# A change to a kernel

A Trainium2 kernel in raw Bass. Each change is traced through the code before it is run; then its result is given, and at the end why.

## The inputs

From the reference program:

~~~python
D_MODEL = 2048
BATCH = 1
SEQ = 256
DEPTH = 1
DEC_BATCH = 8
DEC_SEQ = 8
PAST_LEN = 256
PAGE_SIZE = 128
F32 = jnp.float32
N_META = 16
RMS_EPS = 1e-6
M_H = 4
M_DK = 128
M_DV = 256
M_CHUNK = 64
F_BIAS_INIT = 3.0
A_H = 8
A_DH = 128
IDX_H = 16
IDX_D = 64
TOPK_MAX = 256
Q_BLOCK = 128
REL_BUCKETS = 32
REL_MAX_DIST = 128
PEER_H = 8
PEER_DQ = 256
N_KEYS = 128
N_EXPERTS = N_KEYS * N_KEYS
PEER_TOPK = 16
PEER_BLOCK = 128
IN_SPLITS = (M_H * M_DK, M_H * M_DK, M_H * M_DV, M_H * M_DV, M_H, M_H,
             A_H * A_DH, A_H * A_DH, A_H * A_DH, IDX_H * IDX_D, IDX_D, IDX_H)
P_IN = sum(IN_SPLITS)
MIX = M_H * M_DV + A_H * A_DH
kernel_name = 'mlstm_dsa_peer_hybrid_step'
_drawn_inputs = setup_inputs
def setup_inputs(seed: int = 0) -> dict:
    key = jax.random.key(seed)
    ks = jax.random.split(key, 24)
    n_pages = PAST_LEN // PAGE_SIZE
    n_used = DEC_BATCH * n_pages
    n_pool = n_used + max(1, n_used // 4)
    def nrm(k, shape, s):
        return jax.random.normal(k, shape, F32) * s
    page_table = jax.random.permutation(ks[8], n_pool)[:n_used].reshape(DEC_BATCH, n_pages).astype(jnp.int32)
    return {
        'x_prompt': nrm(ks[0], (BATCH, SEQ, D_MODEL), 1.0),
        'x_sample': nrm(ks[1], (DEC_BATCH, DEC_SEQ, D_MODEL), 1.0),
        'cache_k': nrm(ks[2], (DEPTH, n_pool, PAGE_SIZE, A_H, A_DH), 1.0),
        'cache_v': nrm(ks[3], (DEPTH, n_pool, PAGE_SIZE, A_H, A_DH), 1.0),
        'cache_kidx': nrm(ks[4], (DEPTH, n_pool, PAGE_SIZE, IDX_D), 1.0),
        'state_C': nrm(ks[5], (DEPTH, DEC_BATCH, M_H, M_DK, M_DV), 0.1),
        'state_n': nrm(ks[6], (DEPTH, DEC_BATCH, M_H, M_DK), 0.1),
        'state_m': nrm(ks[7], (DEPTH, DEC_BATCH, M_H), 1.0),
        'page_table': page_table,
        'meta_tokens': nrm(ks[9], (N_META, D_MODEL), 1.0),
        'rel_bias': nrm(ks[10], (REL_BUCKETS, A_H), 0.5),
        'final_norm_g': 1.0 + nrm(ks[11], (D_MODEL,), 0.02),
        'norm1_g': 1.0 + nrm(ks[12], (DEPTH, D_MODEL), 0.02),
        'w_in': nrm(ks[13], (DEPTH, D_MODEL, P_IN), D_MODEL ** -0.5),
        'b_i': nrm(ks[14], (DEPTH, M_H), 0.1),
        'b_f': F_BIAS_INIT + nrm(ks[15], (DEPTH, M_H), 0.1),
        'mh_norm_g': 1.0 + nrm(ks[16], (DEPTH, M_H * M_DV), 0.02),
        'w_out': nrm(ks[17], (DEPTH, MIX, D_MODEL), MIX ** -0.5),
        'norm2_g': 1.0 + nrm(ks[18], (DEPTH, D_MODEL), 0.02),
        'peer_wq': nrm(ks[19], (DEPTH, D_MODEL, PEER_H * PEER_DQ), D_MODEL ** -0.5),
        'peer_k1': nrm(ks[20], (DEPTH, PEER_H, N_KEYS, PEER_DQ // 2), (PEER_DQ // 2) ** -0.5),
        'peer_k2': nrm(ks[21], (DEPTH, PEER_H, N_KEYS, PEER_DQ // 2), (PEER_DQ // 2) ** -0.5),
        'peer_u': nrm(ks[22], (DEPTH, N_EXPERTS, D_MODEL), D_MODEL ** -0.5),
        'peer_v': nrm(ks[23], (DEPTH, N_EXPERTS, D_MODEL), PEER_H ** -0.5),
    }
def setup_inputs(seed=0):
    import zlib
    import numpy as np
    out = dict(_drawn_inputs(seed))
    spreads = {}
    factors = {'final_norm_g': 8.423, 'b_f': 8.0, 'mh_norm_g': 3.107, 'norm2_g': 3.274}
    for name, (base, spread) in spreads.items():
        noise = np.random.default_rng([zlib.crc32(name.encode()), seed]).standard_normal(out[name].shape)
        drawn = base * np.exp(spread * noise) if base else spread * noise
        out[name] = __import__('jax').numpy.asarray(drawn.astype(out[name].dtype))
    for name, factor in factors.items():
        out[name] = (out[name] * factor).astype(out[name].dtype)
    return out
~~~

## The kernel

This version passes the check below. Parts that the changes do not touch are left out, as marked.

~~~python
from contextlib import ExitStack
import numpy as np
import concourse.bass as bass
from concourse import mybir
ALU = mybir.AluOpType
ACT = mybir.ActivationFunctionType
F32 = mybir.dt.float32
I32 = mybir.dt.int32
U32 = mybir.dt.uint32
FR = mybir.dt.float32r
AX_X = mybir.AxisListType.X
P = 128
D = 2048
KC = D // P
META, SEQ, SB, ST = 16, 256, 8, 8
TP = META + SEQ
TS = SB * ST
T = TP + TS
N = SEQ + TS
MH, DK, DV = 4, 128, 256
AH, DH = 8, 128
IH, ID = 16, 64
TOPK_P = 64
PAST, PAGE = 256, 128
TOPK_S = (PAST + ST) // 4
KS = PAST + ST
NK = 128
PH, PK = 8, 16
BUCKETS = 32
EPS = 1e-6
NEG = -1.0e30
GONE = -3.0e38
C_MQ, C_MK, C_MV, C_MO = 0, 512, 1024, 2048
C_IG, C_FG = 3072, 3076
C_AQ, C_AK, C_AV, C_IQ, C_IK, C_IW = 3080, 4104, 5128, 6152, 7176, 7240
J_MQ, J_MK, J_MV, J_MO, J_AQ, J_AK, J_AV, J_IQ = 0, 4, 8, 16, 24, 32, 40, 48
NJ = 56
NAT = [(0, 128), (128, 128), (256, 16), (TP, TS)]
XTILES = [(0, 128), (128, 128), (256, 80)]
NTILES = [(0, 128), (128, 128), (256, 64)]
BTW = 400
RW = 528
NU, NV, ND = 6, 6, 8
LAG = 20
HB = 16
LD = 256
SMALL_LOADS = 11
def bucket_of(rel):
    rel = np.maximum(rel, 0)
    half = BUCKETS // 2
    nf = np.maximum(rel, 1).astype(np.float32)
    scale = np.float32(np.log(128 / half))
    large = half + (np.log(nf / np.float32(half)).astype(np.float32) / scale * np.float32(BUCKETS - half)).astype(np.int32)
    return np.where(rel < half, rel, np.minimum(large, BUCKETS - 1))
def constants():
    p = np.arange(P)
    out = {}
    out["ident"] = np.eye(P)
    out["ones"] = np.ones((P, P))
    out["iota"] = np.tile(np.arange(P), (P, 1))
    s = np.arange(TP)
    out["causal_p"] = np.stack([np.where(s[None] <= META + 128 * i + p[:, None], 0, NEG) for i in range(2)], 1).reshape(P, -1)
    t = META + np.arange(SEQ)
    out["decay_p"] = np.stack([np.where(c + p[:, None] <= t[None], 0, NEG) for c, _ in NAT[:3]], 1).reshape(P, -1)
    r = np.arange(TS)
    same = r[:, None] // ST == r[None] // ST
    out["decay_s"] = np.where(same & (r[:, None] <= r[None]), 0, NEG)
    ks = np.arange(KS)
    out["causal_s"] = np.where(ks[None] <= PAST + (r % ST)[:, None], 0, NEG)
    out["head_row"] = (np.arange(MH)[:, None, None] == np.arange(MH)[None, :, None]).repeat(P, 2).reshape(MH, -1)
    out["spread_h"] = np.arange(IH)[:, None] == (p // ST)[None]
    out["same_t"] = (p % ST)[:, None] == np.tile(np.arange(ST), SB)[None]
    ht = np.arange(AH * ST)
    out["pick_b"] = ((r // ST)[:, None, None] == np.arange(SB)[None, :, None]) & ((r % ST)[:, None, None] == (ht % ST)[None, None])
    out["pick_b"] = out["pick_b"].reshape(TS, -1)
    out["flip"] = np.eye(P)[::-1]
    out["flip_t"] = np.kron(np.eye(AH), np.eye(ST)[::-1])
    out["bucket_hot"] = np.arange(BUCKETS)[:, None] == bucket_of(271 - np.arange(RW))[None]
    at, packed, col = {}, [], 0
    for name, a in out.items():
        at[name] = (col, a.shape)
        packed.append(np.pad(a.astype(np.float32), ((0, P - a.shape[0]), (0, 0))))
        col += a.shape[1]
    return at, np.concatenate(packed, 1)
def plan_jobs():
    jobs = []
    for i in range(3):
        jobs += [("x", i, q) for q in range(KC // 4)]
    jobs += [("gcols",), ("norm1",)]
    jobs += [("gate", 0), ("gate", 1), ("ik",), ("iw",), ("natki",)]
    jobs += [("nat", i, q) for i in range(4) for q in range(7)]
    jobs += [("cols",), ("wcol",), ("n0",), ("bias", 0), ("bias", 1)]
    for h in range(MH):
        jobs += [("mR", h)] + [("mS", h, j) for j in range(3)]
        jobs += [("mN", h, 0), ("mN", h, 1), ("mC", h)]
        jobs += [("mT", h, 0), ("mT", h, 1)]
# ... lines 97 to 120 left out
def build(nc, a, o, consts, const_at):
    JOB = plan_jobs()
    ctx = ExitStack()
    base = 16512
    def at(name, offset, shape, dt=F32):
        return nc.alloc_sbuf_tensor_at(name, shape, dt, offset=base + offset, align_bytes=4)
    def sem(name):
        return ctx.enter_context(nc.semaphore(name))
    U_DR, V_DR = a["peer_u"][0], a["peer_v"][0]
    ROUNDS = [PH * PK, PH * PK, PH * PK // 2]
    FIRST = [0, PH * PK, 2 * PH * PK]
    TOTAL = sum(ROUNDS)
    COLS = [P, P, TS]
    def tail_sync(sp, out, load_weights):
# ... lines 135 to 141 left out
        g = a["final_norm_g"]
        sp.dma_start(gf[:], bass.AP(tensor=g.tensor, offset=g.offset, ap=[[0, P], [1, D]])).then_inc(S["gf_in"], 16)
        for t, (c, w) in enumerate(NTILES):
            sp.wait_ge(S["y_done"], t + 1)
# ... lines 146 to 196 left out
    def tail_scalar(act, link, square_all, root, loop_copy):
        for q in range(4):
            b = take(act, ("k12", q))
            give(nc.scalar.copy(kT12[:, 4 * q:4 * q + 4, :], b[:].rearrange("p (n w) -> p n w", n=4)), ("k12", q))
        act.wait_ge(S["proj_lo"], 2 + 2 * 18)
        act.wait_ge(S["proj_hi"], 2 + 2 * 18)
        square_all(1, h1T, squares2, lambda c: None)
        root(("norm2",), 1, N)
        for k in range(KC):
            act.wait_ge(S["x2_done"], k + 1)
            nc.scalar.copy(x2h[:, k, :], x2[:, k, 0:N]).then_inc(S["x2h_done"], 1)
        loop_copy(3, qqT[:, :, 0:N])
        for i in range(3):
            for q in range(4):
                b = take(act, ("pS", i, q))
                give(nc.scalar.copy(sc[i][:, 4 * q:4 * q + 4, :], b[:].rearrange("p (n w) -> p n w", n=4)), ("pS", i, q))
        for i in range(3):
            for q in range(4):
                b = take(act, ("x2n", i, q))
                give(nc.scalar.copy(x2n[i][:, 512 * q:512 * q + 512], b[:]), ("x2n", i, q))
        def gate_exp(i):
            act.wait_ge(S["best_done"], i + 1)
            nc.scalar.activation(gate[i][:], gate[i][:], ACT.Exp).then_inc(S["gate_exp"], 1)
        def row_scale(t):
            acc, w = bank[4 * (t % 2):4 * (t % 2) + 4], COLS[t]
            act.wait_ge(S["acc_done"], FIRST[t] + ROUNDS[t])
            for d in range(4):
                ins = nc.scalar.activation(ynat[t][0:w, 512 * d:512 * d + 512], acc[d][0:w, :], ACT.Square, accum_out=ssq[0:w, d:d + 1])
            ins.then_inc(S["sums_sq"], 1)
            act.wait_ge(S["sums_ms"], t + 1)
            nc.scalar.activation(ssq[0:w, 0:1], ssq[0:w, 0:1], ACT.Sqrt).then_inc(S["sums_rms"], 1)
        gate_exp(0)
        for t in range(3):
            for h in range(ROUNDS[t] // HB):
                batch = FIRST[t] // HB + h
                cols = slice(HB * h, HB * h + HB)
                act.wait_ge(S["dot_done"], HB * (batch + 1))
                nc.scalar.activation(dots[t % 2][:, cols], dots[t % 2][:, cols], ACT.Gelu).then_inc(S["gelu_done"], 1)
                if t == 0 and h in (1, 4):
                    gate_exp(1 if h == 1 else 2)
                if t and h == 1:
                    row_scale(t - 1)
                act.wait_ge(S["coef_done"], batch + 1)
                for j in range(HB * h, HB * h + HB):
                    r = FIRST[t] + j
                    if r >= ND:
                        act.wait_ge(S["acc_done"], r - ND + 1)
                    src = ident if t < 2 else ident2[:]
                    nc.scalar.activation(diag[r % ND][:, 0:COLS[t]], src, ACT.Copy, scale=coef[t % 2][:, j:j + 1]).then_inc(S["diag_done"], 1)
        row_scale(2)
# ... lines 247 to 266 left out
    def tail_vector(dve, link, mean, loop_copy):
# ... lines 268 to 292 left out
        def candidates(i, k):
            if k % 4 == 0:
                evacuated(dve, ("pS", i, k // 4))
            for r in range(2):
                top = best[:, k, 8 * r:8 * r + 8]
                link(nc.vector.max(top, sc[i][:, k, :]))
                link(nc.vector.max_index(besti[:, k, 8 * r:8 * r + 8], top, sc[i][:, k, :]))
                if r == 0:
                    link(nc.vector.match_replace(sc[i][:, k, :], top, sc[i][:, k, :], GONE))
        def pair_sums(i):
            evacuated(dve, ("pS", 2, 3))
            cview = cand[:].rearrange("p h (k j) -> p h k j", k=PK)
            link(nc.vector.tensor_tensor(cview, rows4(side(best, 0)), cols4(side(best, 1)), ALU.add))
            link(nc.vector.tensor_copy(bestf[:], besti[:]))
        def best_pairs(i, h):
            for r in range(2):
                top = sums[:, h, 8 * r:8 * r + 8]
                link(nc.vector.max(top, cand[:, h, :]))
                link(nc.vector.max_index(pair[:, h, 8 * r:8 * r + 8], top, cand[:, h, :]))
                if r == 0:
                    link(nc.vector.match_replace(cand[:, h, :], top, cand[:, h, :], GONE))
        def places(i):
            nc.vector.tensor_tensor(gate[i][:], sums[:], sums[:, :, 0:1].to_broadcast([P, PH, PK]), ALU.subtract).then_inc(S["best_done"], 1)
            link(nc.vector.tensor_scalar(place[:, 0], pair[:], 4, None, ALU.logical_shift_right))
            link(nc.vector.tensor_scalar(place[:, 1], pair[:], 15, None, ALU.bitwise_and))
            link(nc.vector.tensor_copy(placef[:], place[:]))
        def key_of(n):
            link(nc.vector.tensor_tensor(equal[:], rows4(placef[:, n]), cols4(iota[:, 0:PK].rearrange("p (h k) -> p h k", h=1).to_broadcast([P, PH, PK])), ALU.is_equal))
            link(nc.vector.tensor_tensor(equal[:], equal[:], cols4(side(bestf, n)), ALU.mult))
            link(nc.vector.tensor_reduce(slot[:, n, :].rearrange("p (h k) -> p h k", h=PH), equal[:], AX_X, ALU.add))
# ... lines 323 to 336 left out
        def topk_step(i, u):
            if u < 2 * PH:
                candidates(i, u)
            elif u == 2 * PH:
                pair_sums(i)
            elif u <= 3 * PH:
                best_pairs(i, u - 2 * PH - 1)
            elif u == 3 * PH + 1:
                places(i)
            elif u <= 3 * PH + 3:
                key_of(u - 3 * PH - 2)
        STEPS = 3 * PH + 4
# ... lines 349 to 353 left out
        def coefficients(batch):
            t = 0 if batch < FIRST[1] // HB else 1 if batch < FIRST[2] // HB else 2
            h = batch - FIRST[t] // HB
            cols = slice(HB * h, HB * h + HB)
            weight = gate[t][:].rearrange("p h k -> p (h k)") if t < 2 else gate2[:]
            dve.wait_ge(S["gelu_done"], batch + 1)
            nc.vector.tensor_tensor(coef[t % 2][:, cols], dots[t % 2][:, cols], weight[:, cols], ALU.mult).then_inc(S["coef_done"], 1)
        def row_out(t):
            acc, w = bank[4 * (t % 2):4 * (t % 2) + 4], COLS[t]
            dve.wait_ge(S["sums_sq"], t + 1)
            link(nc.vector.tensor_reduce(gsum[0:w, 0:1], ssq[0:w, 0:4], AX_X, ALU.add))
            nc.vector.tensor_scalar(ssq[0:w, 0:1], gsum[0:w, 0:1], 1.0 / D, EPS, ALU.mult, ALU.add).then_inc(S["sums_ms"], 1)
            dve.wait_ge(S["sums_rms"], t + 1)
            link(nc.vector.reciprocal(gsum[0:w, 1:2], ssq[0:w, 0:1]))
# ... lines 368 to 396 left out
    with ctx:
# ... lines 398 to 402 left out
        small = 7232
        xT = at("xT", 8192, [P, KC, T])
        h1T = xT[:, :, META:T]
        PR = 29696
        CH = T * 4
        projT = at("projT", PR, [P, NJ, T])
        xnat = at("xnat", PR, [P, 3, D])
        WR = PR + NJ * CH
        wring = [at(f"wring{s}", WR + s * 16384, [P, KC, LD]) for s in range(2)]
        xnT = at("xnT", WR + 33024, [P, KC, T])
        mixT = at("mixT", WR + 33024, [P, KC, N])
        NR = WR + 33024 + KC * CH
        mv_nat = at("mv_nat", NR, [P, 4, MH, DV + 1])
        av_nat = at("av_nat", NR + 16448, [P, 4, AH * DH])
        mk_nat = at("mk_nat", NR + 32832, [P, 4, MH * DK])
        squares = [at(f"squares{s}", NR + s * CH, [P, T]) for s in range(2)]
        gate_w = at("gate_w", NR, [P, KC, 8])
        idx_w = at("idx_w", 2048, [P, KC, ID + IH])
        grow = at("grow", NR + 2 * CH + 5632, [56, P])
        WH3 = 187136
        xnh = at("xnh", NR + 512, [P, KC, T], FR)
        xnl = at("xnl", WR + 33024, [P, KC, T], FR)
        wh = {n: [at(f"wh{n}_{s}", o_ + 8192 * s, [P, KC, P], FR) for s in range(2)]
              for n, o_ in ((0, NR + 22016), (3, WH3))}
        wh[1] = wh[0]
        wl = [at(f"wl{s}", WR + s * 16384, [P, KC, LD], FR) for s in range(2)]
        CS = NR + 41024
        c1 = at("c1", CS, [P, const_at["bucket_hot"][0] - NC0])
        def const(name):
            c, shape = const_at[name]
            return c1[0:shape[0], c - NC0:c - NC0 + shape[1]]
# ... lines 434 to 438 left out
        mrow = at("mrow", rows + 3 * CH, [MH, T])
        li = at("li", rows + 4 * CH, [MH, T])
# ... lines 441 to 444 left out
        iwT = at("iwT", rows + 9 * CH, [IH, T])
# ... lines 446 to 453 left out
        bi = at("bi", small, [MH, 1])
        bf = at("bf", small + 4, [MH, 1])
# ... lines 456 to 462 left out
        ML = PR + J_MV * CH
# ... lines 464 to 468 left out
        AV = PR + J_AV * CH
        qz = at("qz", AV, [P, SB * (TS + ST)])
        kwz = at("kwz", AV + 2304, [TS, SB, DK])
        MX = WR + 33024
# ... lines 473 to 485 left out
        SI = PR + 16384
# ... lines 487 to 496 left out
        SW = NR + 16448
# ... lines 498 to 514 left out
        TK = 132096
# ... lines 516 to 522 left out
        QD = WR + 33024
# ... lines 524 to 528 left out
        gate = [at(f"gate{n}", 3584 + 512 * n, [P, PH, PK]) for n in range(3)]
# ... lines 530 to 540 left out
        bank = [ctx.enter_context(nc.psum_tensor(f"bank{i}", [P, 512], F32)) for i in range(8)]
        rb_dram = nc.dram_tensor("rb_dram", (AH, RW), F32).ap()
        bank_free = [sem(f"bank_free{i}") for i in range(8)]
        mm_ready = sem("mm_ready")
        S = {n: sem(n) for n in (
            "const_in", "ki_sent", "v_sent", "m_sent", "nsa_done", "attn_done", "small_in", "x_in",
            "gatew_in", "bhot_in", "bt_in", "act_step", "vec_step", "square", "square_used",
            "rnorm_sqrt", "rnorm_done", "xn_done", "xnh_done", "xnl_done", "w_hi", "w_lo", "w_in0", "w_in1",
            "proj_mm", "proj_lo", "proj_hi", "gates", "gates_ln", "rows_done", "rows_exp", "ones_set",
            "decay_done", "kw_done", "hn", "ssq", "rms", "cout_sent", "c_in0", "c_in1", "c_sent0", "c_sent1",
            "qz_zero", "kwz_done", "natk_sent0", "natk_sent1", "out_sent", "row_sent", "relu_used", "logit_done",
            "exp_done", "prob_done", "iqz_zero", "iqz_done", "kin_in0", "kin_in1", "wz_done", "keepS_done",
            "qpad_zero", "qpad_done", "k_in0", "k_in1", "v_in0", "v_in1", "logitS_done", "expS_done", "probS_done",
# ... lines 554 to 557 left out
        v_in = [sem(f"v_in_{n}") for n in range(NV)]
        def take(eng, key):
            eng.wait_ge(mm_ready, JOB[key] + 1)
            return bank[JOB[key] % 8]
        def give(ins, key):
            return ins.then_inc(bank_free[JOB[key] % 8], 1)
        def evacuated(eng, key):
            eng.wait_ge(bank_free[JOB[key] % 8], JOB[key] // 8 + 1)
        def banks_idle(eng, key, which=range(8)):
            for b in which:
                n = (JOB[key] - b) // 8 + 1
                if n > 0:
                    eng.wait_ge(bank_free[b], n)
# ... lines 571 to 576 left out
        scale_i = float(ID) ** -0.5 * float(IH) ** -0.5
# ... lines 578 to 580 left out
        def _(sp):
            def out(dst, src):
                outs_sent[0] += 1
                sp.dma_start(dst, src).then_inc(S["out_sent"], 16)
            def load_weights(n):
                w, col, iters = w_parts[n]
                with sp.Fori(0, iters) as i:
                    for s in range(2):
                        sp.wait_ge(S["proj_mm"], (i + w_first[n]) * 4 + 2 * (s + 1))
                        src = w.rearrange("(k p) n -> p k n", p=P)[:, :, bass.ds(i * (2 * LD) + (col + LD * s), LD)]
                        sp.dma_start(wring[s][:], src).then_inc(S[f"w_in{s}"], 16)
            sp.dma_start(c0[:], consts[:, 0:NC0]).then_inc(S["const_in"], 16)
            xp, xs, mt = a["x_prompt"][0], a["x_sample"].rearrange("b t d -> (b t) d"), a["meta_tokens"]
# ... lines 594 to 600 left out
            sp.dma_start(grow[48:56, :], a["mh_norm_g"][0].rearrange("(k p) -> k p", p=P)).then_inc(S["small_in"], 16)
            sp.dma_start(c1[:], consts[:, NC0:NC0 + c1.shape[1]]).then_inc(S["small_in"], 16)
            sp.dma_start(bi[:], a["b_i"].rearrange("a h -> h a")).then_inc(S["small_in"], 16)
            sp.dma_start(bf[:], a["b_f"].rearrange("a h -> h a")).then_inc(S["small_in"], 16)
            sp.dma_start(m0[:], a["state_m"][0].rearrange("b h -> h b"), allow_slow_non_contiguous=True).then_inc(S["small_in"], 16)
            sp.dma_start(pages[:], a["page_table"].rearrange("b g -> (b g)").rearrange("(a n) -> a n", a=1)).then_inc(S["small_in"], 16)
            sp.dma_start(nrow[:], a["state_n"][0].rearrange("b h d -> (b h) d")).then_inc(S["small_in"], 16)
            sp.dma_start(relb[:], a["rel_bias"]).then_inc(S["small_in"], 16)
            load_weights(0)
            w = a["w_in"][0].rearrange("(k p) n -> p k n", p=P)
            sp.wait_ge(S["xn_done"], KC)
            sp.dma_start(gate_w[:], w[:, :, C_IG:C_IG + 8]).then_inc(S["gatew_in"], 16)
            sp.dma_start(idx_w[:], w[:, :, C_IK:C_IK + ID + IH]).then_inc(S["gatew_in"], 16)
            load_weights(1)
            evacuated(sp, ("iw",))
            cb = const_at["bucket_hot"][0]
            sp.dma_start(bhot[:], consts[0:BUCKETS, cb:cb + RW]).then_inc(S["bhot_in"], 16)
            def rows_out(name, i, c=None):
                c0_, w_ = NAT[i]
                if i < 3:
                    dst = o[f"{name}_prompt"][0, 0]
                    dst = dst.rearrange("t h d -> t (h d)") if name != "kidx" else dst
                    dst = dst[c0_:c0_ + w_]
                else:
                    dst = o[f"{name}_sample"][0].rearrange("b t h d -> (b t) (h d)") if name != "kidx" \
                        else o[f"{name}_sample"][0].rearrange("b t d -> (b t) d")
                if c is not None:
                    dst = dst[:, c:c + 512]
                return dst
# ... lines 630 to 644 left out
            def load_C(h):
                s = h % 2
                sp.dma_start(C0[s][:, :, 0:DV], a["state_C"][0][:, h].rearrange("b k v -> k b v")).then_inc(S[f"c_in{s}"], 16)
# ... lines 648 to 652 left out
            for h in range(MH):
# ... lines 654 to 656 left out
                if h + 2 < MH:
                    sp.wait_ge(S[f"c_sent{s}"], 16 * (h // 2 + 1))
                    sp.wait_ge(S["nsa_done"], h + 1)
                    load_C(h + 2)
            sp.dma_start(o["m_prompt"][0].rearrange("a h -> h a"), mrow[:, TP - 1:TP], allow_slow_non_contiguous=True).then_inc(S["m_sent"], 16)
            sp.dma_start(o["m_sample"][0].rearrange("b h -> h b"),
                         mrow[:, TP:T].rearrange("h (b t) -> h b t", t=ST)[:, :, ST - 1], allow_slow_non_contiguous=True).then_inc(S["m_sent"], 16)
            evacuated(sp, ("nout",))
            out(o["n_prompt"][0, 0], nrow[0:MH, :])
# ... lines 666 to 670 left out
            src = bass.AP(tensor=rb_dram.tensor, offset=rb_dram.offset, ap=[[1, P], [RW, AH], [1, BTW]])
            sp.dma_start(bt_raw[:], src).then_inc(S["bt_in"], 16)
            for h in range(AH):
                src = bass.AP(tensor=rb_dram.tensor, offset=rb_dram.offset + RW * h + 8, ap=[[1, ST], [1, KS]])
                sp.dma_start(bs_raw[ST * h:ST * h + ST], src).then_inc(S["bt_in"], 16)
            page = [sp.value_load(pages[0:1, n:n + 1], min_val=0, max_val=a["cache_k"].shape[1] - 1) for n in range(2 * SB)]
            for b in range(SB):
# ... lines 678 to 697 left out
        def _(pe):
            def open_bank(key):
                if JOB[key] >= 8:
                    pe.wait_ge(bank_free[JOB[key] % 8], JOB[key] // 8)
                return bank[JOB[key] % 8]
            def close(mm):
                mm.then_inc(mm_ready, 1)
            def flip(out_, in_, rows):
                return pe.transpose(out_, in_, ident[0:rows, 0:rows])
            def norm_sum(key, turn, width, squares_):
                b = open_bank(key)
                for c in range(KC):
                    pe.wait_ge(S["square"], KC * turn + c + 1)
                    mm = pe.matmul(b[:, 0:width], ones, squares_[c % 2][:, 0:width], start=(c == 0), stop=(c == KC - 1))
                    if c < KC - 1:
                        mm.then_inc(S["square_used"], 1)
                close(mm)
            def weight_loop(n, rhs):
                first, iters, width = w_first[n], w_parts[n][2], N if n > 1 else T
                with pe.Fori(0, iters) as i:
                    for s in range(2):
                        if n == 2:
                            pe.wait_ge(S[f"w_in{s}"], (i + (first + 1)) * 16)
                        for c in range(2):
                            dst_ = bank[2 * s + c][:, 0:width]
                            if n != 2:
                                pe.wait_ge(S["w_lo"], i * 4 + (split_from[n] + 2 * s + c + 1))
                            pe.wait_ge(S["proj_lo" if s == 0 else "proj_hi"], (i + first) * 2 + (c + 1))
                            for k in range(KC):
                                if n == 2:
                                    mm = pe.matmul(dst_, wring[s][:, k, c * P:(c + 1) * P], rhs[:, k, :], start=(k == 0), stop=(k == KC - 1))
                                    continue
                                pe.matmul(dst_, wh[n][c][:, k, :], rhs[0][:, k, :], start=(k == 0), stop=False)
                                pe.matmul(dst_, wh[n][c][:, k, :], rhs[1][:, k, :], start=False, stop=False)
                                mm = pe.matmul(dst_, wl[s][:, k, c * P:(c + 1) * P], rhs[0][:, k, :], start=False, stop=(k == KC - 1))
                            mm.then_inc(S["proj_mm"], 1)
            def loop_read(n):
                done = 2 + 2 * (w_first[n] + w_parts[n][2])
                pe.wait_ge(S["proj_lo"], done)
                pe.wait_ge(S["proj_hi"], done)
            pe.sem_inc(S["proj_mm"], 4)
# ... lines 739 to 748 left out
            norm_sum(("norm1",), 0, T, squares)
            banks_idle(pe, ("norm1",), range(4))
            pe.wait_ge(S["xnl_done"], KC)
            weight_loop(0, (xnh, xnl))
            weight_loop(1, (xnh, xnl))
            loop_read(1)
            pe.wait_ge(S["gatew_in"], 32)
            for n in range(2):
                b = open_bank(("gate", n))
                for k in range(KC):
                    pe.matmul(b[0:MH, 0:T], gate_w[:, k, MH * n:MH * n + MH], xnh[:, k, :].bitcast(F32), start=(k == 0), stop=False)
                    mm = pe.matmul(b[0:MH, 0:T], gate_w[:, k, MH * n:MH * n + MH], xnl[:, k, :].bitcast(F32), start=False, stop=(k == KC - 1))
                close(mm)
            b = open_bank(("ik",))
            for e in range(2):
                for k in range(KC):
                    pe.matmul(b[ID * e:ID * e + ID, 0:T], idx_w[:, k, 0:ID], xnh[:, k, :].bitcast(F32), start=(k == 0), stop=False)
                    mm = pe.matmul(b[ID * e:ID * e + ID, 0:T], idx_w[:, k, 0:ID], xnl[:, k, :].bitcast(F32), start=False, stop=(k == KC - 1))
            close(mm)
            b = open_bank(("iw",))
            for k in range(KC):
                pe.matmul(b[0:IH, 0:T], idx_w[:, k, ID:ID + IH], xnh[:, k, :].bitcast(F32), start=(k == 0), stop=False)
                mm = pe.matmul(b[0:IH, 0:T], idx_w[:, k, ID:ID + IH], xnl[:, k, :].bitcast(F32), start=False, stop=(k == KC - 1))
            close(mm)
            b = open_bank(("natki",))
            evacuated(pe, ("ik",))
            for i, (c, w) in enumerate(NAT):
                mm = flip(b[0:w, ID * i:ID * i + ID], ikT[0:ID, c:c + w], ID)
            close(mm)
            for i, (c, w) in enumerate(NAT):
# ... lines 779 to 786 left out
            for j, (c, w) in enumerate(NAT):
                mm = flip(b[0:w, MH * j:MH * j + MH], crow[:, c:c + w], MH)
            for j, (c, w) in enumerate(NTILES):
                mm = flip(b[0:w, 16 + MH * j:16 + MH * j + MH], erow[:, META + c:META + c + w], MH)
            close(mm)
            b = open_bank(("wcol",))
            evacuated(pe, ("iw",))
            for i in range(2):
                mm = flip(b[:, IH * i:IH * i + IH], iwT[:, META + P * i:META + P * i + P], IH)
            close(mm)
            close(flip(open_bank(("n0",))[:, 0:SB * MH], nrow[:], SB * MH))
            pe.wait_ge(S["bhot_in"], 16)
            for n in range(2):
                b = open_bank(("bias", n))
# ... lines 801 to 853 left out
            close(flip(b[0:SB * MH, P:2 * P], nsa[:], P))
            pe.wait_ge(S["bt_in"], 16 * (1 + AH))
            for h in range(AH):
                close(pe.matmul(open_bank(("bt", h))[:, 0:BTW], const("flip"), bt_raw[:, h, :], start=True, stop=True))
# ... lines 858 to 939 left out
        def _(act):
            steps = [0]
            def link(ins):
                steps[0] += 1
                ins.then_inc(S["act_step"], 1)
                act.wait_ge(S["act_step"], steps[0])
            def square_all(turn, src, squares_, ready):
                for c in range(KC):
                    ready(c)
                    if c >= 2:
                        act.wait_ge(S["square_used"], (KC - 1) * turn + c - 1)
                    nc.scalar.activation(squares_[c % 2][:, 0:src.shape[2]], src[:, c, :], ACT.Square).then_inc(S["square"], 1)
            def root(key, turn, width):
                evacuated(act, key)
                nc.scalar.activation(rnorm[:, 0:width], rnorm[:, 0:width], ACT.Sqrt).then_inc(S["rnorm_sqrt"], 1)
            def loop_copy(n, dst):
                first, iters, width = w_first[n], w_parts[n][2], dst.shape[2]
                def high(i, c):
                    if c % 2 == 0:
                        act.wait_ge(S[f"w_in{c // 2}"], (i + (first + 1)) * 16)
                    act.wait_ge(S["proj_mm"], (i + first) * 4 + (c + 3))
                    nc.scalar.copy(wh[n][c % 2][:], wring[c // 2][:, :, P * (c % 2):P * (c % 2) + P]).then_inc(S["w_hi"], 1)
                with act.Fori(0, iters) as i:
                    high(i, 0)
                    high(i, 1)
                    for c in range(2):
                        high(i, 2 + c)
                        act.wait_ge(S["proj_mm"], (i + first) * 4 + (5 + c))
                        nc.scalar.copy(dst[:, bass.ds(i * 4 + c, 1), :], bank[c][:, 0:width].rearrange("p (a t) -> p a t", a=1))\
                            .then_inc(S["proj_lo"], 1)
# ... lines 970 to 974 left out
            def x_ready(c):
                if c % 4 == 0:
                    for i in range(3):
                        evacuated(act, ("x", i, c // 4))
            square_all(0, xT, squares, x_ready)
            root(("norm1",), 0, T)
            for k in range(KC):
                act.wait_ge(S["xn_done"], k + 1)
                nc.scalar.copy(xnh[:, k, :], xnT[:, k, :]).then_inc(S["xnh_done"], 1)
            loop_copy(0, projT[:, 0:J_AQ, :])
            loop_copy(1, projT[:, J_AQ:NJ, :])
            b = take(act, ("ik",))
            give(nc.scalar.copy(ikT[:], b[:, 0:T]), ("ik",))
            b = take(act, ("iw",))
            give(nc.scalar.mul(iwT[:], b[0:IH, 0:T], scale_i), ("iw",))
            act.wait_ge(S["proj_hi"], 2 + 2 * 14)
            link(nc.scalar.activation(projT[:, J_MO:J_MO + 8, :], projT[:, J_MO:J_MO + 8, :], ACT.Sigmoid))
            act.wait_ge(S["gates"], 1)
            link(nc.scalar.activation(tmp[:], tmp[:], ACT.Exp, scale=-1.0))
            nc.scalar.activation(tmp[:], tmp[:], ACT.Ln, bias=1.0).then_inc(S["gates_ln"], 1)
            b = take(act, ("natki",))
# ... lines 996 to 1059 left out
                b = take(act, ("sO", q))
                give(nc.scalar.copy(mixT[:, AH:2 * AH, SEQ + ST * q:SEQ + ST * (q + 1)], b[:, 0:AH * ST].rearrange("p (h t) -> p h t", h=AH)),
                     ("sO", q))
            tail_scalar(act, link, square_all, root, loop_copy)
        @block.gpsimd
        def _(pool):
            evacuated(pool, ("iw",))
            evacuated(pool, ("gcols",))
            nc.gpsimd.memset(mv_nat[:, :, :, DV:DV + 1], 1.0).then_inc(S["ones_set"], 1)
            evacuated(pool, ("nat", 3, 3))
            nc.gpsimd.memset(qz[:], 0.0).then_inc(S["qz_zero"], 1)
            evacuated(pool, ("nout",))
            nc.gpsimd.memset(iqz[:], 0.0)
            nc.gpsimd.memset(wz[:], 0.0).then_inc(S["iqz_zero"], 1)
            pool.wait_ge(S["iqz_done"], 1)
            pool.wait_ge(S["attn_done"], 1)
            nc.gpsimd.memset(qpad[:], 0.0).then_inc(S["qpad_zero"], 1)
            tail_pool(pool)
        @block.vector
        def _(dve):
            steps = [0]
            def link(ins):
                steps[0] += 1
                ins.then_inc(S["vec_step"], 1)
                dve.wait_ge(S["vec_step"], steps[0])
            def mean(key, turn, width):
                b = take(dve, key)
                give(nc.vector.tensor_scalar(rnorm[:, 0:width], b[:, 0:width], 1.0 / D, EPS, ALU.mult, ALU.add), key)
                dve.wait_ge(S["rnorm_sqrt"], turn + 1)
                nc.vector.reciprocal(rnorm[:, 0:width], rnorm[:, 0:width]).then_inc(S["rnorm_done"], 1)
                dve.wait_ge(S["rnorm_done"], turn + 1)
            def loop_copy(n, dst):
                first, iters, width = w_first[n], w_parts[n][2], dst.shape[2]
                def low(i, c):
                    dve.wait_ge(S["w_hi"], i * 4 + (split_from[n] + c + 1))
                    part = slice(P * (c % 2), P * (c % 2) + P)
                    nc.vector.tensor_tensor(wl[c // 2][:, :, part], wring[c // 2][:, :, part], wh[n][c % 2][:].bitcast(F32), ALU.subtract)\
                        .then_inc(S["w_lo"], 1)
                def copy_last(i, c):
                    dve.wait_ge(S["proj_mm"], (i + (first - 1)) * 4 + (5 + c))
                    nc.vector.tensor_copy(dst[:, bass.ds(i * 4 + (c - 4), 1), :], bank[c][:, 0:width].rearrange("p (a t) -> p a t", a=1))\
                        .then_inc(S["proj_hi"], 1)
                for c in range(4):
                    low(0, c)
                with dve.Fori(1, iters) as i:
                    for c in range(4):
                        low(i, c)
                        if c < 2:
                            copy_last(i, 2 + c)
                for c in range(2, 4):
                    copy_last(iters, c)
# ... lines 1111 to 1122 left out
            for c in range(KC):
                nc.vector.scalar_tensor_tensor(xnT[:, c, :], xT[:, c, :], gcol[:, c:c + 1], rnorm[:], ALU.mult, ALU.mult)\
                    .then_inc(S["xn_done"], 1)
            for k in range(KC):
                dve.wait_ge(S["xnh_done"], k + 1)
                nc.vector.tensor_tensor(xnl[:, k, :], xnT[:, k, :], xnh[:, k, :].bitcast(F32), ALU.subtract).then_inc(S["xnl_done"], 1)
            loop_copy(0, projT[:, 0:J_AQ, :])
            loop_copy(1, projT[:, J_AQ:NJ, :])
            b = take(dve, ("gate", 0))
            give(nc.vector.tensor_scalar(li[:], b[0:MH, 0:T], bi[:, 0:1], None, ALU.add), ("gate", 0))
            b = take(dve, ("gate", 1))
            give(nc.vector.tensor_scalar(mrow[:], b[0:MH, 0:T], bf[:, 0:1], None, ALU.add), ("gate", 1))
            evacuated(dve, ("gate", 1))
            link(nc.vector.tensor_scalar(tmp[:], mrow[:], -1.0, None, ALU.mult))
            nc.vector.tensor_tensor(tmp[:], tmp[:], mrow[:], ALU.max).then_inc(S["gates"], 1)
            dve.wait_ge(S["gates_ln"], 1)
            link(nc.vector.scalar_tensor_tensor(lf[:], mrow[:], 0.0, tmp[:], ALU.min, ALU.subtract))
            link(nc.vector.memset(tmp[:], 0.0))
            spans = [(0, TP, 0.0)] + [(TP + ST * q, ST, m0[:, q:q + 1]) for q in range(SB)]
# ... lines 1142 to 1147 left out
            nc.vector.tensor_tensor(wrow[:, TP:T].rearrange("h (b t) -> h b t", t=ST), rrow[:, TP:T].rearrange("h (b t) -> h b t", t=ST),
                                    m0[:].rearrange("h (b a) -> h b a", a=1).to_broadcast([MH, SB, ST]), ALU.add).then_inc(S["rows_done"], 1)
            dve.wait_ge(S["ones_set"], 1)
            for i, (_, w) in enumerate(NAT):
# ... lines 1152 to 1167 left out
            for n in range(2):
                b = take(dve, ("bias", n))
                give(nc.vector.tensor_copy(brow[:, n * (RW // 2):(n + 1) * (RW // 2)], b[0:AH, 0:RW // 2]), ("bias", n))
            def head_output(b, rows_, i, e, turn, key, ht):
                s0, s1, s2 = (st[0:rows_, n + i:n + i + 1] for n in (0, 2, 4))
                link(nc.vector.tensor_scalar(s1, b[0:rows_, DV:DV + 1], -1.0, None, ALU.mult))
# ... lines 1174 to 1178 left out
                link(nc.vector.tensor_tensor_reduce(cout[0:rows_, :], ht[0:rows_, :], ht[0:rows_, :], 1.0, 0.0, ALU.mult, ALU.add, s2))
                nc.vector.tensor_scalar(s2, s2, 1.0 / DV, EPS, ALU.mult, ALU.add).then_inc(S["ssq"], 1)
                dve.wait_ge(S["rms"], turn)
                link(nc.vector.reciprocal(s0, s2))
                nc.vector.tensor_scalar(ht[0:rows_, :], ht[0:rows_, :], s0, None, ALU.mult).then_inc(S["hn"], 1)
            def mix_in(b, h, width, col, key):
                for c in range(2):
                    ins = nc.vector.scalar_tensor_tensor(mixT[:, 2 * h + c, col:col + width], b[:, c * width:(c + 1) * width], gcol[:, 48 + 2 * h + c:49 + 2 * h + c],
                                                         projT[:, J_MO + 2 * h + c, META + col:META + col + width], ALU.mult, ALU.mult)
                give(ins, key)
# ... lines 1189 to 1191 left out
            dve.wait_ge(S["row_sent"], 16)
            dve.wait_ge(S["act_step"], 1)
            mask = const("decay_p")
            for h in range(MH):
# ... lines 1196 to 1317 left out
            link(nc.vector.tensor_scalar(keepS[:], scoreS[:], -2.0e38, NEG, ALU.is_gt, ALU.mult))
            nc.vector.tensor_tensor(keepS[:], keepS[:], const("causal_s"), ALU.add).then_inc(S["keepS_done"], 1)
            dve.wait_ge(S["qpad_zero"], 1)
            for h in range(AH):
                ins = nc.vector.tensor_copy(qpad[:, :, (TS + ST) * h:(TS + ST) * h + ST], projT[:, J_AQ + h, TP:T].rearrange("p (b t) -> p b t", t=ST))
            ins.then_inc(S["qpad_done"], 1)
            for q in range(SB + 1):
                if q < SB:
# ... lines 1326 to 1332 left out
                    link(nc.vector.reciprocal(top8S[:, 0:1], stS[:, 2 + q % 2:3 + q % 2]))
                    nc.vector.tensor_scalar(logitS[q % 2][:], logitS[q % 2][:], top8S[:, 0:1], None, ALU.mult).then_inc(S["probS_done"], 1)
            tail_vector(dve, link, mean, loop_copy)
INS = ["x_prompt", "x_sample", "cache_k", "cache_v", "cache_kidx", "state_C", "state_n", "state_m", "page_table",
       "meta_tokens", "rel_bias", "final_norm_g", "norm1_g", "w_in", "b_i", "b_f", "mh_norm_g", "w_out", "norm2_g",
       "peer_wq", "peer_k1", "peer_k2", "peer_u", "peer_v"]
OUTS = [("y_prompt", (1, SEQ, D)), ("y_sample", (SB, ST, D)),
# ... lines 1340 to 1343 left out
def kernel(**inputs):
# ... lines 1345 to 1347 left out
    arrays, a, o = {}, {}, {}
    for name in INS:
        arrays[f"in_{name}"] = np.ascontiguousarray(inputs[name])
        dt = mybir.dt.from_np(arrays[f"in_{name}"].dtype)
        a[name] = nc.dram_tensor(f"in_{name}", arrays[f"in_{name}"].shape, dt, kind="ExternalInput").ap()
    for name, shape in OUTS:
        o[name] = nc.dram_tensor(f"out_{name}", shape, F32, kind="ExternalOutput").ap()
    const_at, packed = constants()
    arrays["in_constants"] = packed
    consts = nc.dram_tensor("in_constants", packed.shape, F32, kind="ExternalInput").ap()
    build(nc, a, o, consts, const_at)
    r = run_bass_kernel_spmd(nc, [arrays], core_ids=[0])
    return tuple(r.results[0][f"out_{name}"] for name, _ in OUTS)
~~~

## The check

Each version is built for the chip and then run in the instruction-level simulator with its race detector on. The run must end, and the outputs must be finite and agree with the reference within bounds. A version can fail by a data race, a semaphore race, a deadlock, NaN or inf, wrong values, a read of memory that it has not written, or a refusal by the build. The simulator fills memory that was never written with NaN and refuses most reads of bytes that still belong to an earlier tile.

## Change 1, to the kernel above

~~~diff
--- before.py
+++ after.py
@@ -45,6 +45,8 @@
 HB = 16
 LD = 256
 SMALL_LOADS = 11
+SM_W = (128, 80)
+SM = 208
 def bucket_of(rel):
     rel = np.maximum(rel, 0)
     half = BUCKETS // 2
@@ -87,7 +89,7 @@
     for i in range(3):
         jobs += [("x", i, q) for q in range(KC // 4)]
     jobs += [("gcols",), ("norm1",)]
-    jobs += [("gate", 0), ("gate", 1), ("ik",), ("iw",), ("natki",)]
+    jobs += [("ik",), ("gi",), ("natki",)]
     jobs += [("nat", i, q) for i in range(4) for q in range(7)]
     jobs += [("cols",), ("wcol",), ("n0",), ("bias", 0), ("bias", 1)]
     for h in range(MH):
@@ -416,8 +418,6 @@
         av_nat = at("av_nat", NR + 16448, [P, 4, AH * DH])
         mk_nat = at("mk_nat", NR + 32832, [P, 4, MH * DK])
         squares = [at(f"squares{s}", NR + s * CH, [P, T]) for s in range(2)]
-        gate_w = at("gate_w", NR, [P, KC, 8])
-        idx_w = at("idx_w", 2048, [P, KC, ID + IH])
         grow = at("grow", NR + 2 * CH + 5632, [56, P])
         WH3 = 187136
         xnh = at("xnh", NR + 512, [P, KC, T], FR)
@@ -544,7 +544,7 @@
         mm_ready = sem("mm_ready")
         S = {n: sem(n) for n in (
             "const_in", "ki_sent", "v_sent", "m_sent", "nsa_done", "attn_done", "small_in", "x_in",
-            "gatew_in", "bhot_in", "bt_in", "act_step", "vec_step", "square", "square_used",
+            "ws_in", "ws_hi", "ws_lo", "gate_rows", "bhot_in", "bt_in", "act_step", "vec_step", "square", "square_used",
             "rnorm_sqrt", "rnorm_done", "xn_done", "xnh_done", "xnl_done", "w_hi", "w_lo", "w_in0", "w_in1",
             "proj_mm", "proj_lo", "proj_hi", "gates", "gates_ln", "rows_done", "rows_exp", "ones_set",
             "decay_done", "kw_done", "hn", "ssq", "rms", "cout_sent", "c_in0", "c_in1", "c_sent0", "c_sent1",
@@ -607,12 +607,10 @@
             sp.dma_start(nrow[:], a["state_n"][0].rearrange("b h d -> (b h) d")).then_inc(S["small_in"], 16)
             sp.dma_start(relb[:], a["rel_bias"]).then_inc(S["small_in"], 16)
             load_weights(0)
-            w = a["w_in"][0].rearrange("(k p) n -> p k n", p=P)
-            sp.wait_ge(S["xn_done"], KC)
-            sp.dma_start(gate_w[:], w[:, :, C_IG:C_IG + 8]).then_inc(S["gatew_in"], 16)
-            sp.dma_start(idx_w[:], w[:, :, C_IK:C_IK + ID + IH]).then_inc(S["gatew_in"], 16)
             load_weights(1)
-            evacuated(sp, ("iw",))
+            sp.wait_ge(S["proj_mm"], 4 + 4 * 13 + 2)
+            sp.dma_start(wring[0][:, :, 0:SM], a["w_small"].rearrange("(k p) n -> p k n", p=P)).then_inc(S["ws_in"], 16)
+            evacuated(sp, ("gi",))
             cb = const_at["bucket_hot"][0]
             sp.dma_start(bhot[:], consts[0:BUCKETS, cb:cb + RW]).then_inc(S["bhot_in"], 16)
             def rows_out(name, i, c=None):
@@ -752,24 +750,15 @@
             weight_loop(0, (xnh, xnl))
             weight_loop(1, (xnh, xnl))
             loop_read(1)
-            pe.wait_ge(S["gatew_in"], 32)
-            for n in range(2):
-                b = open_bank(("gate", n))
+            for n, key in enumerate((("ik",), ("gi",))):
+                w = SM_W[n]
+                b = open_bank(key)
+                pe.wait_ge(S["ws_lo"], n + 1)
                 for k in range(KC):
-                    pe.matmul(b[0:MH, 0:T], gate_w[:, k, MH * n:MH * n + MH], xnh[:, k, :].bitcast(F32), start=(k == 0), stop=False)
-                    mm = pe.matmul(b[0:MH, 0:T], gate_w[:, k, MH * n:MH * n + MH], xnl[:, k, :].bitcast(F32), start=False, stop=(k == KC - 1))
+                    pe.matmul(b[0:w, 0:T], wh[0][n][:, k, 0:w], xnh[:, k, :], start=(k == 0), stop=False)
+                    pe.matmul(b[0:w, 0:T], wh[0][n][:, k, 0:w], xnl[:, k, :], start=False, stop=False)
+                    mm = pe.matmul(b[0:w, 0:T], wl[0][:, k, P * n:P * n + w], xnh[:, k, :], start=False, stop=(k == KC - 1))
                 close(mm)
-            b = open_bank(("ik",))
-            for e in range(2):
-                for k in range(KC):
-                    pe.matmul(b[ID * e:ID * e + ID, 0:T], idx_w[:, k, 0:ID], xnh[:, k, :].bitcast(F32), start=(k == 0), stop=False)
-                    mm = pe.matmul(b[ID * e:ID * e + ID, 0:T], idx_w[:, k, 0:ID], xnl[:, k, :].bitcast(F32), start=False, stop=(k == KC - 1))
-            close(mm)
-            b = open_bank(("iw",))
-            for k in range(KC):
-                pe.matmul(b[0:IH, 0:T], idx_w[:, k, ID:ID + IH], xnh[:, k, :].bitcast(F32), start=(k == 0), stop=False)
-                mm = pe.matmul(b[0:IH, 0:T], idx_w[:, k, ID:ID + IH], xnl[:, k, :].bitcast(F32), start=False, stop=(k == KC - 1))
-            close(mm)
             b = open_bank(("natki",))
             evacuated(pe, ("ik",))
             for i, (c, w) in enumerate(NAT):
@@ -790,7 +779,7 @@
                 mm = flip(b[0:w, 16 + MH * j:16 + MH * j + MH], erow[:, META + c:META + c + w], MH)
             close(mm)
             b = open_bank(("wcol",))
-            evacuated(pe, ("iw",))
+            evacuated(pe, ("gi",))
             for i in range(2):
                 mm = flip(b[:, IH * i:IH * i + IH], iwT[:, META + P * i:META + P * i + P], IH)
             close(mm)
@@ -983,10 +972,14 @@
                 nc.scalar.copy(xnh[:, k, :], xnT[:, k, :]).then_inc(S["xnh_done"], 1)
             loop_copy(0, projT[:, 0:J_AQ, :])
             loop_copy(1, projT[:, J_AQ:NJ, :])
+            act.wait_ge(S["ws_in"], 16)
+            for n in range(2):
+                act.wait_ge(S["proj_mm"], 4 + 4 * 13 + 3 + n)
+                nc.scalar.copy(wh[0][n][:, :, 0:SM_W[n]], wring[0][:, :, P * n:P * n + SM_W[n]]).then_inc(S["ws_hi"], 1)
             b = take(act, ("ik",))
             give(nc.scalar.copy(ikT[:], b[:, 0:T]), ("ik",))
-            b = take(act, ("iw",))
-            give(nc.scalar.mul(iwT[:], b[0:IH, 0:T], scale_i), ("iw",))
+            b = take(act, ("gi",))
+            give(nc.scalar.mul(iwT[:], b[64:64 + IH, 0:T], scale_i), ("gi",))
             act.wait_ge(S["proj_hi"], 2 + 2 * 14)
             link(nc.scalar.activation(projT[:, J_MO:J_MO + 8, :], projT[:, J_MO:J_MO + 8, :], ACT.Sigmoid))
             act.wait_ge(S["gates"], 1)
@@ -1063,7 +1056,7 @@
             tail_scalar(act, link, square_all, root, loop_copy)
         @block.gpsimd
         def _(pool):
-            evacuated(pool, ("iw",))
+            evacuated(pool, ("gi",))
             evacuated(pool, ("gcols",))
             nc.gpsimd.memset(mv_nat[:, :, :, DV:DV + 1], 1.0).then_inc(S["ones_set"], 1)
             evacuated(pool, ("nat", 3, 3))
@@ -1128,11 +1121,14 @@
                 nc.vector.tensor_tensor(xnl[:, k, :], xnT[:, k, :], xnh[:, k, :].bitcast(F32), ALU.subtract).then_inc(S["xnl_done"], 1)
             loop_copy(0, projT[:, 0:J_AQ, :])
             loop_copy(1, projT[:, J_AQ:NJ, :])
-            b = take(dve, ("gate", 0))
-            give(nc.vector.tensor_scalar(li[:], b[0:MH, 0:T], bi[:, 0:1], None, ALU.add), ("gate", 0))
-            b = take(dve, ("gate", 1))
-            give(nc.vector.tensor_scalar(mrow[:], b[0:MH, 0:T], bf[:, 0:1], None, ALU.add), ("gate", 1))
-            evacuated(dve, ("gate", 1))
+            for n in range(2):
+                dve.wait_ge(S["ws_hi"], n + 1)
+                part = slice(P * n, P * n + SM_W[n])
+                nc.vector.tensor_tensor(wl[0][:, :, part], wring[0][:, :, part], wh[0][n][:, :, 0:SM_W[n]].bitcast(F32), ALU.subtract).then_inc(S["ws_lo"], 1)
+            b = take(dve, ("gi",))
+            nc.vector.tensor_scalar(li[:], b[0:MH, 0:T], bi[:, 0:1], None, ALU.add)
+            nc.vector.tensor_scalar(mrow[:], b[32:32 + MH, 0:T], bf[:, 0:1], None, ALU.add).then_inc(S["gate_rows"], 1)
+            dve.wait_ge(S["gate_rows"], 1)
             link(nc.vector.tensor_scalar(tmp[:], mrow[:], -1.0, None, ALU.mult))
             nc.vector.tensor_tensor(tmp[:], tmp[:], mrow[:], ALU.max).then_inc(S["gates"], 1)
             dve.wait_ge(S["gates_ln"], 1)
@@ -1352,6 +1348,14 @@
         a[name] = nc.dram_tensor(f"in_{name}", arrays[f"in_{name}"].shape, dt, kind="ExternalInput").ap()
     for name, shape in OUTS:
         o[name] = nc.dram_tensor(f"out_{name}", shape, F32, kind="ExternalOutput").ap()
+    w = arrays["in_w_in"][0]
+    small = np.zeros((D, SM), w.dtype)
+    small[:, 0:ID] = small[:, ID:2 * ID] = w[:, C_IK:C_IK + ID]
+    small[:, P:P + MH] = w[:, C_IG:C_IG + MH]
+    small[:, P + 32:P + 32 + MH] = w[:, C_FG:C_FG + MH]
+    small[:, P + 64:P + 64 + IH] = w[:, C_IW:C_IW + IH]
+    arrays["in_w_small"] = small
+    a["w_small"] = nc.dram_tensor("in_w_small", small.shape, F32, kind="ExternalInput").ap()
     const_at, packed = constants()
     arrays["in_constants"] = packed
     consts = nc.dram_tensor("in_constants", packed.shape, F32, kind="ExternalInput").ap()
~~~

### Trace

1. The hunks, in the diff's order.
- Constants `SM_W = (128, 80)` and `SM = 208` are added.
- `plan_jobs`: four jobs (`gate 0`, `gate 1`, `ik`, `iw`) become `ik` and `gi`, so every later job moves down by two.
- The buffers `gate_w` and `idx_w` go. The semaphore `gatew_in` goes; `ws_in`, `ws_hi`, `ws_lo` and `gate_rows` come in.
- SP: the two gate DMAs and the `xn_done` wait go. One DMA into `wring[0][:, :, 0:SM]` follows `load_weights(1)`, and the wait before `bhot` is on `gi`.
- PE: four small jobs become two three-term matmul groups on `wh[0][n]`, `wl[0]`, `xnh` and `xnl`. `wcol` waits on `gi`.
- ACT: two copies into `wh[0][n]`; `iwT` is read from PSUM partitions 64 to 79; ACT gives `gi`.
- Pool: the first wait is on `gi`.
- DVE: two subtractions into `wl[0]`; `li` and `mrow` are read from the `gi` bank; `gate_rows` is incremented and waited on.
- Host: `w_small` of shape (2048, 208) is packed.

2. Job numbers. The `x` jobs are 0 to 11, `gcols` 12, `norm1` 13. Now `ik` is 14 (bank 6), `gi` 15 (bank 7), `natki` 16 (bank 0), and `nat` starts at 17 (bank 1). `("nat", 0, 6)` is job 23, bank 7. The weight loops use banks 0 to 3 outside the job count. `natki` now lands on bank 0, and `loop_read(1)` waits for 2 + 2·14 = 30 on both `proj_lo` and `proj_hi`, so the last loop copy out of bank 0 has finished. Closed.

3. Is `wring[0]` free when the small DMA lands? `wl[0]` sits at the same offset as `wring[0]` (`WR + s * 16384`), so PE's reads of `wl[0]` matter too. `proj_mm` starts at 4 from `pe.sem_inc(S["proj_mm"], 4)`. There are 56 projection blocks at four per trip, so 14 trips. The first trip ends at 8 and the seventh at 32; the last begins at 56. Its two slot 0 groups bring the count to 57 and 58, and SP waits for 4 + 52 + 2 = 58. Each group's last matmul increments, and matmuls complete in program order. Those matmuls had waited on `w_lo`, hence on the copies that read `wring[0]`. Closed by the wait on 58.

4. Are `wh[0][0]` and `wh[0][1]` free? In the last trip groups c = 2 and c = 3 of the four read them and raise the count to 59 and 60. ACT waits for `4 + 4 * 13 + 3 + n`, which is 59, then 60. The total is 60, so neither wait can hang. Closed.

5. Who writes the small operands before PE reads them? SP fills columns 0 to 207; ACT waits `ws_in` 16, the full DMA count. ACT copies columns 0:128, then 128:208, into `wh[0][0]` and `wh[0][1][:, :, 0:80]`. DVE waits `ws_hi` n + 1 and subtracts in place over the same `part`. ACT's second copy may overlap DVE's first subtraction, but the columns are disjoint. PE waits `ws_lo` n + 1, which follows `ws_hi`. It reads `wl[0][:, k, 128:208]` for n = 1, all written. Closed.

6. Do the values land in the right rows? Columns 0:64 and 64:128 both hold the index key, so `ikT` receives it twice, as the old e loop gave. Columns 128, 160 and 192 start the input gate, forget gate and index weights; in `gi` those are output rows 0, 32 and 64. The reads are `b[0:MH]`, `b[32:32 + MH]` and `b[64:64 + IH]`, quadrant starts that match. Padding is zero from `np.zeros`. The output is 336 fp32 columns, within a 512-column bank. The three-term split is the one `weight_loop` uses, so no loss of accuracy stands out.

7. Removed waits. SP lost `xn_done`, but it guarded `gate_w`, which lay over `squares`; the new DMA does not touch that space. `wring[0]`, `xnh` and `wh[0]` must survive `gi`: SP, Pool and PE's later steps pass `gi` first, and ACT and DVE take `gi` before their later stores. Closed as far as the printed lines go.

8. ACT and DVE now read bank 7 together. ACT reads partitions 64 to 79; DVE reads 0 to 3, then 32 to 35. The Trainium skill's PSUM page says two engines collide on the same bank and 32-partition quadrant, while different quadrants of one bank run clean. The quadrants are 2, 0 and 1, so this pair closes by that rule.

9. Does `mrow` reach the next DVE instruction? `.then_inc(S["gate_rows"], 1)` and `dve.wait_ge(S["gate_rows"], 1)` order it. `li` is issued earlier on the same strict FIFO engine. This replaces `evacuated(dve, ("gate", 1))`, but only DVE waits on `gate_rows`.

10. Who releases bank 7 after `gi`? The only release is ACT's `give(nc.scalar.mul(iwT[:], b[64:64 + IH, 0:T], scale_i), ("gi",))`. The two DVE reads do not touch `bank_free[7]`. The old code gave each gate bank from the DVE instruction that read it. `open_bank(("nat", 0, 6))` waits for `bank_free[7]` at 23 // 8 = 2, met by the gives of job 7 and job 15, the second by ACT. Can PE write bank 7 while DVE still reads rows 0 to 3 or 32 to 35?

11. Does any other wait on PE cover those reads? `natki` waits on `ik`, given by ACT. Jobs 17 to 22 open banks 1 to 6 and need jobs 9 to 14, all released before or independently of the `li` and `mrow` reads. PE's last wait on DVE in the printed code is `ws_lo` 2, before `gi` is computed. `gate_rows` is never awaited by PE. ACT's wait on `gates` comes after its give, so it adds no order. The body of the `nat` loop is partly left out; its unseen lines cannot name `gate_rows`, which this diff introduces. No printed wait on `rows_exp`-type results stands before job 23.

12. What overlaps? `nat` with i = 0 covers c, w = (0, 128), and its transposes write `b[0:w, ...]`, so rows 0 to 3 and 32 to 35 of bank 7 are included, the same quadrants DVE reads. In practice natki and six nat jobs stand between, so DVE would usually be done, and values would come out right. That is a matter of timing, not of a wait; the pair remains unordered.

13. Weighing. The DMA and split-weight chain is closed by `proj_mm` 58, 59, 60 and the `ws_*` semaphores, and no cycle appears. The fault is the unreleased DVE reads of bank 7 against PE's write in job 23, present on every schedule as an ordering gap, though its damage depends on timing. The forecast is a data race reported by the race detector; the main doubt is a hidden wait in the `nat` loop or a detector that goes by time.

Verdict before the run: it fails with a data race (chance of passing: 17 in 100).

### Result

The version failed with a data race.

~~~text
PsumBankConflict: PSUM bank conflict (core 0): PE WRITE(bank7) and the earlier DVE READ(bank7) both use PSUM bank 7, partitions 0-31, and nothing orders them: the earlier instruction is DVE instruction #128 and engine PE is only synchronized with DVE instructions through #127.
Prior Instruction I-9804 : DVE TensorScalarPtr wait:S[mm_ready]>=16 out=[dt.float32@li_80_set:[[336, 4], [1, 336]]] in=[dt.float32@bank7_set:[[512, 4], [1, 336]], dt.float32@bi_93_set:[[1, 4], [1, 1]]] op0=AluOpType.add reverse0=False op1=AluOpType.bypass reverse1=False apply_transpose=False is_tensor_scalar_addr=False is_scalar_tensor_tensor=False is_tensor_tensor_scan=False negate_second_output=False 
Current Instruction I-1497 :  PE Matmult wait:S[bank_free7]>=2 out=[dt.float32@bank7_set:[[512, 128], [1, 128]]] in=[dt.float32@c0_49_set:[[384, 128], [1, 128]], dt.float32@projT_53_set+1344:[[18816, 128], [1, 128]]] start_tensor_calc=True stop_tensor_calc=True is_transpose=True tile_size=(128, 128) tile_position=(0, 0) 
~~~

## Trying a fix

Steps 10 to 12 found this. Current I-1497 is job 23's transpose, passing on `bank_free7` at 2; prior I-9804, DVE #128, is the `li` read of job 15, while PE is synchronized through #127. ACT's give must follow both DVE reads; waiting there covers every `gi` waiter.

~~~diff
--- before.py
+++ after.py
@@ -980,4 +980,5 @@
             give(nc.scalar.copy(ikT[:], b[:, 0:T]), ("ik",))
             b = take(act, ("gi",))
+            act.wait_ge(S["gate_rows"], 1)
             give(nc.scalar.mul(iwT[:], b[64:64 + IH, 0:T], scale_i), ("gi",))
             act.wait_ge(S["proj_hi"], 2 + 2 * 14)
~~~

The `mrow` instruction raises `gate_rows` after `li` on the same in-order engine, so ACT's `bank_free[7]` increment now follows both reads. DVE reaches that increment with `ws_hi` 2 and `mm_ready` 16, both supplied before ACT's new wait, so no cycle appears. Counts and space stay the same. The remaining risk is a second fault in left-out lines, such as buffer overlays or the banks shifted by two jobs. Chance of passing: 84 in 100.

The patched version passed the check.

The pass confirms that ordering ACT's give after both DVE reads removes the reported conflict; the patched version was not run on a chip. It cures the fault for all waiters on `gi`. It gives up the overlap of ACT's bank 7 read with the two DVE reads, as the wait stands before `nc.scalar.mul`, and keeps the whole change. The printed lines show no second place to mend.

## Why change 1 failed

The deciding rule comes from the code: where the next writer waits on nothing but the bank's release, that release must follow every reader of the quadrants it writes. Before the change each gate bank was given by the DVE instruction that read it, so every such bank had one reader and its own release. The new wait also covers `li`, because the Trainium skill calls the VectorE queue strict FIFO.

The Trainium skill's PSUM page says a TensorE write and a VectorE read on one bank and quadrant at once raise an error and return wrong data. On a chip `li` or `mrow` could come out wrong if they overlapped; how often they would was not tested.

The trace in hindsight. The forecast before the run was right. Steps 10 and 11 decided it.

Step 11 has one false phrase: "PE's last wait on DVE in the printed code is `ws_lo` 2". Job 21, bank 5, later waits for `bank_free[5]` at 2, met by DVE's give of `norm1`, job 13. That DVE instruction precedes the subtractions, so the conclusion stands.

Step 12 rested on left-out lines for the `nat` write; the message shows 128 partitions. Its "DVE would usually be done" is a guess, not run.

The result settles both doubts of step 13: no hidden wait orders the pair, and the checker objects to the missing order. Step 8's ACT and DVE reads no longer overlap in the patched version, so that run does not test step 8's quadrant rule.

Step 7 says too much where it has ACT take `gi` before its later stores: ACT stores `ikT` before it takes `gi`, and the address of `ikT` is in left-out lines. The patched version keeps that order.

To carry over. When several PSUM jobs are merged into one bank read by two engines, check that the single increment which frees the bank is ordered after the reads of every engine, not only after the read that carries it.
